# A change to a kernel

A Trainium2 kernel in raw Bass. Each change is traced through the code before it is run; then its result is given, and at the end why.

## The inputs

From the reference program:

~~~python
D_MODEL = 2048
BATCH = 1
SEQ = 256
DEPTH = 2
N_MIXERS = 2
HGRN_EXPAND = 128
HGRN_HEADS = D_MODEL // HGRN_EXPAND
HGRN_F_DIM = HGRN_HEADS * HGRN_EXPAND
HGRN_I_DIM = D_MODEL
HGRN_HEAD_I = HGRN_I_DIM // HGRN_HEADS
CHUNK = 64
CONV_WIDTH = 3
D_FF = 5632
EPS = 1e-6
N_HGRN = (DEPTH + 1) // 2
N_SC = DEPTH // 2
kernel_name = "hgrn2_shortconv_interleaved_trunk"
_drawn_inputs = setup_inputs
def setup_inputs(seed: int = 0) -> dict:
    key = jax.random.key(seed)
    ks = jax.random.split(key, 16)
    f32 = jnp.float32
    def w(k, shape, fan_in):
        return jax.random.normal(k, shape, f32) * (fan_in ** -0.5)
    def gain(k, shape):
        return 1.0 + 0.02 * jax.random.normal(k, shape, f32)
    return {
        "x": jax.random.normal(ks[0], (BATCH, SEQ, D_MODEL), f32),
        "norm_mix": gain(ks[1], (DEPTH, D_MODEL)),
        "norm_ffn": gain(ks[2], (DEPTH, D_MODEL)),
        "hgrn_w_in": w(ks[3], (N_HGRN, D_MODEL, 2 * HGRN_F_DIM + 2 * HGRN_I_DIM), D_MODEL),
        "hgrn_lb_table": 0.1 * jax.random.normal(ks[4], (DEPTH + 1, HGRN_F_DIM), f32),
        "hgrn_out_norm": gain(ks[5], (N_HGRN, HGRN_I_DIM)),
        "hgrn_w_out": w(ks[6], (N_HGRN, HGRN_I_DIM, D_MODEL), HGRN_I_DIM),
        "sc_w_in": w(ks[7], (N_SC, D_MODEL, 3 * D_MODEL), D_MODEL),
        "sc_conv": w(ks[8], (N_SC, CONV_WIDTH, D_MODEL), CONV_WIDTH),
        "sc_w_out": w(ks[9], (N_SC, D_MODEL, D_MODEL), D_MODEL),
        "ffn_w_up": w(ks[10], (DEPTH, D_MODEL, 2 * D_FF), D_MODEL),
        "ffn_conv": w(ks[11], (DEPTH, CONV_WIDTH, 2 * D_FF), CONV_WIDTH),
        "ffn_w_down": w(ks[12], (DEPTH, D_FF, D_MODEL), D_FF),
        "final_norm": gain(ks[13], (D_MODEL,)),
    }
def setup_inputs(seed=0):
    import zlib
    import numpy as np
    out = dict(_drawn_inputs(seed))
    spreads = {}
    factors = {'hgrn_lb_table': 7.612, 'hgrn_out_norm': 3.49, 'final_norm': 7.726, 'norm_ffn': 5.137}
    for name, (base, spread) in spreads.items():
        noise = np.random.default_rng([zlib.crc32(name.encode()), seed]).standard_normal(out[name].shape)
        drawn = base * np.exp(spread * noise) if base else spread * noise
        out[name] = __import__('jax').numpy.asarray(drawn.astype(out[name].dtype))
    for name, factor in factors.items():
        out[name] = (out[name] * factor).astype(out[name].dtype)
    return out
~~~

## The kernel

This version passes the check below. Parts that the changes do not touch are left out, as marked.

~~~python
from contextlib import ExitStack
import concourse.bass as bass
from concourse import mybir
F32 = mybir.dt.float32
F32R = mybir.dt.float32r
U8 = mybir.dt.uint8
ALU = mybir.AluOpType
ACT = mybir.ActivationFunctionType
P = 128
D = 2048
T = 256
FF = 5632
TAPS = 3
EPS = 1e-6
DT = D // P
FT = FF // P
HEADS = 16
TG = 4
GC = TG * P
KC = 2
KW = 4
TW = 2
GW = TW * P
RING = 4
STAGES = 2
SETS = 2
RUN = 2
LEVELS = [1, 2, 4, 8, 16, 32, 64, 128]
HALF = P // 2
MASKS = (2 + len(LEVELS) - 1) * P
NORM_MIX, NORM_FFN, LB, OUT_NORM = 0, 2 * DT, 4 * DT, 7 * DT
SC_CONV = 8 * DT
FFN_CONV = SC_CONV + TAPS * DT
FFN_ROWS = 2 * TAPS * 2 * FT
PARS = FFN_CONV + FFN_ROWS
class Phase:
    def __init__(self, before, n, groups, k_tiles, scales=0, corrects=True, parts=2):
        self.n, self.groups, self.cpg, self.parts = n, groups, k_tiles // KC, parts
        self.cpi, self.api = groups * self.cpg, groups * parts
        self.scales, self.corrections = scales, self.api if corrects else 0
        self.c0 = before.c0 + before.n * before.cpi if before else 0
        self.a0 = before.a0 + before.n * before.api if before else 0
        self.scaled0 = before.scaled0 + before.n * before.scales if before else 0
        self.corr0 = before.corr0 + before.n * before.corrections if before else 0
        assert self.cpi % RING == 0 and self.c0 % RING == 0 and self.api % SETS == 0
    def steps(self, first, g):
        if self.parts == 1:
            order = [(0, k) for k in range(self.cpg)]
        elif first and g == 0 and self.cpg == 8:
            order = [(0, 0), (0, 1), (1, 0), (0, 2), (1, 1), (0, 3), (1, 2), (1, 3)]
        else:
            order = [(part, k) for part in range(2) for k in range(self.cpg // 2)]
        last = self.cpg // self.parts - 1
        return [(part, k, k == 0, k == last) for part, k in order]
HGRN_IN = Phase(None, 4, 4, DT, scales=3)
HGRN_OUT = Phase(HGRN_IN, 2, 2, DT)
UP0 = Phase(HGRN_OUT, 11, 2, DT, scales=2)
DOWN0 = Phase(UP0, 2, 2, FT, corrects=False)
SC_IN = Phase(DOWN0, 2, 6, DT, scales=6)
SC_OUT = Phase(SC_IN, 2, 2, DT, corrects=False)
UP1 = Phase(SC_OUT, 11, 2, DT, scales=2)
DOWN1 = Phase(UP1, 2, 2, FT, corrects=False, parts=1)
CHUNKS = DOWN1.c0 + DOWN1.n * DOWN1.cpi
S_X = [0, 2, 3, 4]
S_PAR, S_CONV_PAR = 1, 5
CONV_PAR_AT = 3
X_EARLY = 2
X_LOADED_BEFORE = {1: 1, 3: 2, 4: 3}
X_LATE = {0: 2, 2: 3}
SQUARES_AT = [1, 3, 4, 5]
SQUARES_BY = [4, 8, 16, 24, 32]
S_RS_HGRN = S_CONV_PAR + 1
S_HGRN = S_RS_HGRN + 1
LEVEL, OUTPUT = range(2)
PLAN = [(2, LEVEL, -1), (4, LEVEL, 0), (5, LEVEL, 1), (7, LEVEL, 2), (8, LEVEL, 3), (10, LEVEL, 4),
        (12, LEVEL, 5), (13, LEVEL, 6), (15, LEVEL, 7), (18, OUTPUT, 0)]
V_GROUP = 2
LEAD = 2
HGRN_STAGES = len(PLAN)
RS_AT = 6
LATE_RS_AT = 8
S_RS_OUT = S_HGRN + HGRN_STAGES * HGRN_IN.n
S_RS_UP0, S_RS_SC, S_RS_UP1, S_H = (S_RS_OUT + n for n in (1, 2, 3, 4))
TURN_H_AT = [6, 9, 12, 15]
def loop(e, phase, body, peel_last=False):
    body(0, True)
    end = phase.n - peel_last
    if end > 2:
        with e.Fori(1, end) as i:
            body(i, False)
    elif end == 2:
        body(1, False)
    if peel_last:
        body(phase.n - 1, False)
def trunk(nc, x, norm_mix, norm_ffn, hgrn_w_in, hgrn_lb_table, hgrn_out_norm, hgrn_w_out, sc_w_in, sc_conv,
          sc_w_out, ffn_w_up, ffn_conv, ffn_w_down, final_norm, identity, level_masks, out):
    with ExitStack() as ctx:
        def sb(name, shape, dt=F32):
            return ctx.enter_context(nc.sbuf_tensor(name, shape, dt))
        def sem(name):
            return ctx.enter_context(nc.semaphore(name))
        with nc.sbuf_tensor("act", [P, FT, 2, T], F32R) as act:
# ... lines 103 to 105 left out
        def scratch(name, shape, dt=F32):
            return scratch_at.enter_context(nc.sbuf_tensor(name, shape, dt))
# ... lines 108 to 148 left out
        acc = ctx.enter_context(nc.psum_tensor("acc", [P, SETS, TW, 2 * T], F32))
        side = ctx.enter_context(nc.psum_tensor("side", [P, STAGES, TG * T], F32))
# ... lines 151 to 195 left out
        def mirrored(tokens):
            return tokens[..., ::-1]
        def at(i, per, first):
            return i * per + first
        def rows_of(phase, w, k, part, col):
            if phase.parts == 1:
                return w[k * KC * P:(k + 1) * KC * P, bass.ds(col, GC)].rearrange("(k p) n -> p k n", p=P)
            return w[k * KW * P:(k + 1) * KW * P, bass.ds(col + part * GW, GW)].rearrange("(k p) n -> p k n", p=P)
        def raw_slot(phase, c):
            if phase.parts == 1:
                return raw[:, c % RING].rearrange("p a n -> p (a n)").rearrange("p (k n) -> p k n", k=KC)
            return raw[:, c % RING]
        @block.sync
        def _(sp):
            def stream(phase, w, column):
                def body(i, first):
                    for g in range(phase.groups):
                        for kk, (part, k, _, _) in enumerate(phase.steps(first, g)):
                            c = phase.c0 + g * phase.cpg + kk
                            if first and phase is HGRN_IN and g == 0 and kk in X_LOADED_BEFORE:
                                load_x(X_LOADED_BEFORE[kk])
                                if X_LOADED_BEFORE[kk] == DT // TG - 1:
                                    load_late_parameters()
                            sp.wait_ge(lo_ready, at(i, phase.cpi, c + 1))
                            sp.sem_inc(loads_begun, 1)
                            sp.dma_start(raw_slot(phase, c), rows_of(phase, w, k, part, column(i, g))) \
                                .then_inc(w_loaded[c % RING], 16)
                loop(sp, phase, body)
            def load_x(g):
                sp.dma_start(x_tok[:, :, g * GC:(g + 1) * GC],
                             x[0, :, g * GC:(g + 1) * GC].rearrange("(b p) n -> p b n", p=P)).then_inc(x_loaded[g], 16)
            def load_late_parameters():
                sp.dma_start(rows[0:TAPS * DT, 1, :], sc_conv.rearrange("l a (t p) -> (l a t) p", p=P)) \
                    .then_inc(conv_rows_loaded, 16)
                fc = ffn_conv.rearrange("l a (t p) -> (l a t) p", p=P)
                sp.dma_start(rows[:, 2:6, :], fc[0:4 * P, :].rearrange("(t p) n -> p t n", p=P)) \
                    .then_inc(conv_rows_loaded, 16)
                sp.dma_start(rows[0:FFN_ROWS - 4 * P, 6, :], fc[4 * P:FFN_ROWS, :]).then_inc(conv_rows_loaded, 16)
                sp.dma_start(masks[:], level_masks).then_inc(masks_loaded, 16)
            load_x(0)
            sp.wait_ge(rows_loaded, 16 * 4)
            stream(HGRN_IN, hgrn_w_in[0], lambda i, g: i * GC + [D, 0, 2 * D, 3 * D][g])
            stream(HGRN_OUT, hgrn_w_out[0], lambda i, g: i * (2 * GC) + g * GC)
            stream(UP0, ffn_w_up[0], lambda i, g: i * GC + g * FF)
            stream(DOWN0, ffn_w_down[0], lambda i, g: i * (2 * GC) + g * GC)
            stream(SC_IN, sc_w_in[0], lambda i, g: i * (2 * GC) + (g // 3) * GC + [D, 2 * D, 0][g % 3])
            stream(SC_OUT, sc_w_out[0], lambda i, g: i * (2 * GC) + g * GC)
            stream(UP1, ffn_w_up[1], lambda i, g: i * GC + g * FF)
            stream(DOWN1, ffn_w_down[1], lambda i, g: i * (2 * GC) + g * GC)
            y = out[0].rearrange("(b p) n -> p b n", p=P)
            for n in (2, 0, 3, 1):
                sp.wait_ge(*((y_scaled, n + 1) if n < 2 else (y_tok_ready, n - 1)))
                sp.dma_start(y[:, :, n * GC:(n + 1) * GC], y_tok[:, :, n * GC:(n + 1) * GC]).then_inc(y_stored, 16)
            sp.wait_ge(y_stored, 16 * (DT // TG))
        @block.gpsimd
        def _(pool):
            for t in (ones, sq_acc, pad):
                nc.gpsimd.memset(t[:], 1.0 if t is ones else 0.0).then_inc(inits, 1)
            nc.gpsimd.memset(a_diag[:], 0.0).then_inc(inits, 1)
        @block.scalar
        def _(act_e):
# ... lines 257 to 262 left out
            def split(i, phase, c):
                act_e.wait_ge(w_loaded[c % RING], at(i, 4 * phase.cpi, 16 * (c // RING + 1)))
                act_e.wait_ge(hi_used, at(i, phase.cpi, c + 1))
                nc.scalar.activation(w_parts[:, c % RING, :, 0, :], raw[:, c % RING], ACT.Copy).then_inc(hi_ready, 1)
            def correction(i, phase, g, part, c):
                done = hi_used if phase is HGRN_IN and g == V_GROUP else lo_used
                act_e.wait_ge(done, at(i, phase.cpi, c + 1 + RING))
                a = g * phase.parts + part
                act_e.wait_ge(acc_free, at(i, phase.api, phase.a0 + a + SETS))
                if phase is HGRN_IN and g == V_GROUP:
                    for b in range(T // P):
                        o = nc.scalar.activation(corr[:, b, :], acc[:, a % SETS, b, T:], ACT.Copy,
                                                 scale=rs[:, T + b:T + b + 1])
                else:
                    o = nc.scalar.activation(corr[:], acc[:, a % SETS, :, T:], ACT.Copy)
                o.then_inc(corr_ready, 1)
            def phase_of(phase, pieces, peel_last=False):
                def body(i, first):
                    for g in range(phase.groups):
                        for kk, (part, _, _, ends) in enumerate(phase.steps(first, g)):
                            c = phase.c0 + g * phase.cpg + kk
                            last = isinstance(i, int) and i * phase.cpi + c + RING >= CHUNKS
                            if not last:
                                split(i, phase, c + RING)
                            if ends and phase.corrections:
                                correction(i, phase, g, part, c)
                            pieces(i, first, g, kk)
                loop(act_e, phase, body, peel_last)
            def take_x(g):
                act_e.wait_ge(stage_done, S_X[g] + 1)
                nc.scalar.activation(h[:, g * TG:(g + 1) * TG, :],
                                     side[:, S_X[g] % STAGES].rearrange("p (j t) -> p j t", j=TG), ACT.Copy) \
                    .then_inc(h_ready, 1)
                act_e.wait_ge(h_ready, g + 1)
            def root(n, width=T):
                act_e.wait_ge(var_ready, n + 1)
                nc.scalar.activation(std[:, 0:width], std[:, 0:width], ACT.Sqrt).then_inc(std_ready, 1)
            def high_parts(tile, weight, n=TG):
                for j in range(n):
                    o = nc.scalar.activation(xn[:, bass.ds(tile + j, 1), 0, :], h[:, bass.ds(tile + j, 1), :],
                                             ACT.Copy, scale=par[:, bass.ds(weight + tile + j, 1)])
                o.then_inc(xhi_ready, 1)
            def residual(i, r, part, tile, weight):
                act_e.wait_ge(h_ready, at(i, 4, r + part + 1))
                high_parts(tile + part * TW, weight, TW)
                nc.scalar.activation(ta[:, part * TW:(part + 1) * TW, :], h[:, bass.ds(tile + part * TW, TW), :],
                                     ACT.Square).then_inc(sq_ready, 1)
            def residual_phase(phase, r0, weight, rs_n=None, carry=None):
                def pieces(i, first, g, kk):
                    if carry and first:
                        carry(g, kk)
                    if rs_n is not None and first and (g, kk) == (0, RS_AT):
                        root(rs_n)
                    part, _, _, ends = phase.steps(first, g)[kk]
                    tile = i * (2 * TG) + g * TG
                    if rs_n is not None and kk == phase.cpg - 1:
                        for part in range(phase.parts):
                            residual(i, r0 + g * phase.parts, part, tile, weight)
                    elif rs_n is None and ends:
                        residual(i, r0 + g * phase.parts, part, tile, weight)
                phase_of(phase, pieces)
            def up_phase(phase, n, rs_n):
                def pieces(i, first, g, kk):
                    if first and (g, kk) == (0, RS_AT):
                        root(rs_n)
                    if (g, kk) == (1, 2):
                        act_e.wait_ge(conv_ready, at(i, 1, n + 1))
                        nc.scalar.activation(ta[:], ta[:], ACT.Silu).then_inc(silu_ready, 1)
                phase_of(phase, pieces)
            act_e.wait_ge(inits, 1)
            nc.scalar.activation(std[:, 0:1], ones[:, 0:1], ACT.Copy)
            for g in range(X_EARLY):
# ... lines 335 to 337 left out
                high_parts(g * TG, NORM_MIX)
                split(0, HGRN_IN, 2 * g)
                split(0, HGRN_IN, 2 * g + 1)
                if g == 0:
                    act_e.wait_ge(lb_max_ready, 1)
                    nc.scalar.activation(lb_exp[:], lb_exp[:], ACT.Exp).then_inc(lb_exp_ready, 1)
            def output_steps(i, g, kk):
                if (g, kk) == (0, 0):
                    act_e.wait_ge(scaled_ready, at(i, HGRN_IN.scales, 3))
                    nc.scalar.activation(tb[:], ta[:], ACT.Sigmoid).then_inc(gate_sig, 1)
                if (g, kk) == (0, 3):
                    act_e.wait_ge(stage_free, at(i, HGRN_STAGES, S_HGRN + HGRN_STAGES + STAGES))
                    nc.scalar.activation(qh[:], o_sb[:], ACT.Square).then_inc(sq_ready, 1)
            def hgrn(i, first, g, kk):
# ... lines 352 to 354 left out
                if first and g == 0 and kk in SQUARES_AT:
# ... lines 356 to 358 left out
                    nc.scalar.activation([ta, tb][n % 2][:], h[:, n * TG:(n + 1) * TG, :], ACT.Square) \
                        .then_inc(sq_ready, 1)
                if first and (g, kk) == (0, HGRN_IN.cpg - 1):
                    root(0, T + 2)
                if first and g == 1 and kk % 2 == 1:
# ... lines 364 to 367 left out
                if (g, kk) in ((1, 0), (2, 0)):
                    act_e.wait_ge(scaled_ready, at(i, HGRN_IN.scales, g))
                    nc.scalar.activation(tb[:], ta[:], ACT.Sigmoid).then_inc(gate_sig, 1)
                if not first:
                    output_steps(i - 1, g, kk)
            phase_of(HGRN_IN, hgrn)
            residual_phase(HGRN_OUT, 4, NORM_FFN, rs_n=1, carry=lambda g, kk: output_steps(HGRN_IN.n - 1, g, kk))
            up_phase(UP0, 0, 2)
            residual_phase(DOWN0, 12, NORM_MIX + DT)
            def sc(i, first, g, kk):
                if first and (g, kk) == (0, RS_AT):
                    root(3)
            phase_of(SC_IN, sc)
            residual_phase(SC_OUT, 20, NORM_FFN + DT)
            up_phase(UP1, UP0.n, 4)
            def final(i, first, g, kk):
                if first and (g, kk) == (0, 0):
                    act_e.wait_ge(lo_used, DOWN1.c0 + RING)
                    act_e.dma_start(final_w[:], final_norm.partition_broadcast(P)).then_inc(final_w_loaded, 16)
                    nc.scalar.activation(std[:, 0:1], ones[:, 0:1], ACT.Sqrt)
                if kk == DOWN1.cpg - 1:
                    n = i * DOWN1.groups + g
                    for b in range(T // P):
                        act_e.wait_ge(sum_ready, n * (T // P) + b + 1)
                        nc.scalar.activation(ta[:, 2 * b:2 * b + 2, :].rearrange("p j t -> p (j t)"),
                                             h_tok[:, b, n * GC:(n + 1) * GC], ACT.Square,
                                             accum_out=sq_tok[:, n, b:b + 1]).then_inc(sq_tok_ready, 1)
            phase_of(DOWN1, final, peel_last=True)
            act_e.wait_ge(var_ready, 6)
            nc.scalar.activation(std[:, 0:T // P], std[:, 0:T // P], ACT.Sqrt).then_inc(std_ready, 1)
# ... lines 398 to 405 left out
        def _(dve):
            v = nc.vector
            links = [0, 0, 0]
            def link(ins, i):
                links[2] += 1
                ins.then_inc(chain, 1)
                dve.wait_ge(chain, at(i, links[1], links[0] + links[2]))
            def mark(ins):
                links[2] += 1
                return ins.then_inc(chain, 1)
            def await_mark(i):
                dve.wait_ge(chain, at(i, links[1], links[0] + links[2]))
            def phase_of(phase, pieces, peel_last=False, ahead=None, into=None):
                def body(i, first):
                    links[2] = 0
                    for g in range(phase.groups):
                        for kk, (part, _, _, ends) in enumerate(phase.steps(first, g)):
                            c = phase.c0 + g * phase.cpg + kk
                            last = isinstance(i, int) and i * phase.cpi + c + RING >= CHUNKS
                            if ahead:
                                ahead(i, g, kk)
                            if not last:
                                split(i, phase, c + RING)
                            if ends and phase.corrections:
# ... lines 430 to 438 left out
            def split(i, phase, c):
                dve.wait_ge(hi_ready, at(i, phase.cpi, c + 1))
                dve.wait_ge(lo_used, at(i, phase.cpi, c + 1))
                v.tensor_tensor(w_parts[:, c % RING, :, 1, :], raw[:, c % RING],
                                w_parts[:, c % RING, :, 0, :].bitcast(F32), ALU.subtract).then_inc(lo_ready, 1)
            once_steps = [0]
            def then(ins):
                once_steps[0] += 1
                ins.then_inc(once_chain, 1)
                dve.wait_ge(once_chain, once_steps[0])
            def rms(n, stage, width=T):
                dve.wait_ge(stage_done, stage + 1)
                v.memset(sq_acc[:], 0.0)
                v.tensor_scalar(std[:, 0:width], side[:, stage % STAGES, 0:width], 1.0 / D, EPS, ALU.mult, ALU.add) \
                    .then_inc(var_ready, 1)
                dve.wait_ge(var_ready, n + 1)
                v.sem_inc(stage_free, 1)
                dve.wait_ge(std_ready, n + 1)
                then(v.reciprocal(rs[:, 0:width], std[:, 0:width]))
            def corrected(i, phase, g, part, dst):
                a = g * phase.parts + part
                dve.wait_ge(corr_ready, at(i, phase.corrections, phase.corr0 + a + 1))
                if phase is HGRN_IN and g == V_GROUP:
                    for b in range(T // P):
                        o = v.scalar_tensor_tensor(
                            out=vt[:, part * TW:(part + 1) * TW, b, :],
                            in0=acc[:, a % SETS, b, 0:T].rearrange("p (c d) -> p c d", d=P), scalar=rs[:, T + b:T + b + 1],
                            in1=corr[:, b, :].rearrange("p (c d) -> p c d", d=P), op0=ALU.mult, op1=ALU.add)
                else:
                    o = v.tensor_tensor(dst[:, part * TW:(part + 1) * TW, :], acc[:, a % SETS, :, 0:T],
                                        corr[:], ALU.add)
                o.then_inc(acc_free, 1)
            def await_corrected(i, phase, g):
                dve.wait_ge(acc_free, at(i, phase.api, phase.a0 + (g + 1) * phase.parts + SETS))
            def scaled(i, phase, g, n, dst):
                await_corrected(i, phase, g)
                v.tensor_tensor(dst, dst, rs[:, None, 0:T].to_broadcast([P, TG, T]), ALU.mult) \
                    .then_inc(scaled_ready, 1)
            def await_scaled(i, phase, n):
                dve.wait_ge(scaled_ready, at(i, phase.scales, phase.scaled0 + n + 1))
            def add_squares(i, per, n, sums, src):
                dve.wait_ge(sq_ready, at(i, per, n + 1))
                dve.wait_ge(sq_sum, at(i, per, sums))
                v.tensor_tensor(sq_acc[:], sq_acc[:], src, ALU.add).then_inc(sq_sum, 1)
            def low_parts(i, per, r, tile, weight, n=TG):
                dve.wait_ge(xhi_ready, at(i, per, r + 1))
                for j in range(n):
                    o = v.scalar_tensor_tensor(out=xn[:, bass.ds(tile + j, 1), 1, :], in0=h[:, bass.ds(tile + j, 1), :],
                                               scalar=par[:, bass.ds(weight + tile + j, 1)],
                                               in1=xn[:, bass.ds(tile + j, 1), 0, :].bitcast(F32),
                                               op0=ALU.mult, op1=ALU.subtract)
                o.then_inc(xn_ready, 1)
            def split_act(i, tile, src):
                dst = act[:, bass.ds(tile, TG), :, :]
                link(v.tensor_copy(dst[:, :, 0, :], src), i)
                v.tensor_tensor(dst[:, :, 1, :], src, dst[:, :, 0, :].bitcast(F32), ALU.subtract).then_inc(act_ready, 1)
            late = [0, 0]
            carried = []
            def convolve(link, dst, column, step, tiles=range(TG)):
                for tap in reversed(range(TAPS)):
                    for j in tiles:
                        w = par[:, bass.ds(column + tap * step + j, 1)]
                        src = pad[:, j, tap:tap + T]
                        if tap == TAPS - 1:
                            o = v.tensor_scalar(dst[:, j, :], src, w, None, ALU.mult)
                        else:
                            o = v.scalar_tensor_tensor(out=dst[:, j, :], in0=src, scalar=w, in1=dst[:, j, :],
                                                       op0=ALU.mult, op1=ALU.add)
# ... lines 507 to 509 left out
            def normed(i, phase, r, sq, part, tile, weight):
                low_parts(i, 4, r + part, tile + part * TW, weight, TW)
                add_squares(i, 4, sq + part, sq + part, ta[:, part * TW:(part + 1) * TW, :])
            def residual_phase(phase, r0, sq0, weight, rs_n=None, rs_stage=None):
                carry = carried.pop() if carried else None
                def pieces(i, first, g, kk):
                    if carry and first:
                        carry(g, kk)
                    if rs_n is not None and first and (g, kk) == (0, RS_AT):
                        rms(rs_n, rs_stage)
                    part, _, _, ends = phase.steps(first, g)[kk]
                    tile = i * (2 * TG) + g * TG
                    r, sq = (n0 + g * phase.parts for n0 in (r0, sq0))
                    if rs_n is not None and kk == phase.cpg - 1:
                        await_corrected(i, phase, g)
                        link(v.tensor_tensor(tb[:], tb[:], rs[:, None, 0:T].to_broadcast([P, TG, T]), ALU.mult), i)
# ... lines 526 to 528 left out
                        for part in range(phase.parts):
                            dve.wait_ge(h_ready, at(i, 4, r + part + 1))
                            normed(i, phase, r, sq, part, tile, weight)
                    elif rs_n is None and ends:
                        a = g * phase.parts + part
                        c = phase.c0 + g * phase.cpg + kk
                        dst = h[:, bass.ds(tile + part * TW, TW), :]
                        dve.wait_ge(lo_used, at(i, phase.cpi, c + 1 + RING))
# ... lines 537 to 542 left out
            def up_phase(phase, n, rs_n, rs_stage, conv):
                late_links = 7
                late_base = late[0]
                def late_steps(i, g, kk):
                    def late_link(ins):
                        late[1] += 1
                        ins.then_inc(late_chain, 1)
                        dve.wait_ge(late_chain, at(i, late_links, late_base + late[1]))
# ... lines 551 to 561 left out
                    elif kk == 3:
                        late_link(v.tensor_copy(act[:, bass.ds(i * TG, TG), 0, :], tb[:]))
                    else:
                        dst = act[:, bass.ds(i * TG, TG), :, :]
                        v.tensor_tensor(dst[:, :, 1, :], tb[:], dst[:, :, 0, :].bitcast(F32), ALU.subtract) \
                            .then_inc(act_ready, 1)
                        assert late[1] == late_links
                def pieces(i, first, g, kk):
                    if first and (g, kk) == (0, RS_AT):
                        rms(rs_n, rs_stage)
                    if not first:
                        late_steps(i - 1, g, kk)
                    if kk == phase.cpg - 1:
                        scaled(i, phase, g, g, pad[:, :, TAPS - 1:])
                    if (g, kk) == (1, 0):
                        await_scaled(i, phase, 0)
                        convolve(lambda ins: link(ins, i), ta, conv + i * TG, 2 * FT, (0, 1))
                    if (g, kk) == (1, 1):
                        convolve(lambda ins: link(ins, i), ta, conv + i * TG, 2 * FT, (2, 3)).then_inc(conv_ready, 1)
# ... lines 581 to 583 left out
            def lower_bound():
                table = par[:, LB:LB + 3 * HEADS].rearrange("p (r h) -> p r h", r=3)
                then(v.tensor_tensor(lb_max[:], table[:, 0], table[:, 1], ALU.max))
                then(v.tensor_tensor(lb_max[:], lb_max[:], table[:, 2], ALU.max))
                v.tensor_tensor(lb_exp[:], table, lb_max[:, None, :].to_broadcast([P, 3, HEADS]), ALU.subtract) \
                    .then_inc(lb_max_ready, 1)
            def lower_bound_rest():
                dve.wait_ge(lb_exp_ready, 1)
                then(v.tensor_tensor(lb_max[:], lb_exp[:, 0], lb_exp[:, 1], ALU.add))
                then(v.tensor_tensor(lb_max[:], lb_max[:], lb_exp[:, 2], ALU.add))
                then(v.reciprocal(lb_max[:], lb_max[:]))
                then(v.tensor_tensor(lb[:], lb_exp[:, 0], lb_max[:], ALU.mult))
                then(v.tensor_scalar(one_less_lb[:], lb[:], -1.0, 1.0, ALU.mult, ALU.add))
# ... lines 597 to 599 left out
            def x_taken(g):
                dve.wait_ge(h_ready, g + 1)
                v.sem_inc(stage_free, 1)
# ... lines 603 to 609 left out
            for g in range(X_EARLY):
                if g:
                    x_taken(g)
                low_parts(0, 0, g, g * TG, NORM_MIX)
                split(0, HGRN_IN, 2 * g)
                split(0, HGRN_IN, 2 * g + 1)
                if g == 0:
                    lower_bound_rest()
            last = HGRN_IN.cpg - 1
            def halves(t, n):
                return t.rearrange("p j (b z n) -> p (j b) z n", z=2, n=n)
            def keys(t, b, n):
                block = t[:, :, b * P:(b + 1) * P]
                return (mirrored(block) if b else block).rearrange("p j (w z n) -> p j w z n", z=2, n=n)[:, :, :, b]
            def level_operands(i, m):
                n = LEVELS[m]
# ... lines 626 to 634 left out
                for b in range(T // P):
                    if n == 1:
                        o = v.tensor_copy(k_to[:, :, :, b], keys(kh, b, n))
                    else:
                        o = v.tensor_tensor(k_to[:, :, :, b], keys(kh, b, n), keys(suf, b, n), ALU.mult)
                o.then_inc(qk_ready, 1)
                if n == 1:
                    v.memset(su[:, :, 1], 1.0)
                    mark(v.tensor_copy(su[:, :, 0], pre[:, :, 1]))
                else:
                    dve.wait_ge(qk_ready, at(i, 1 + len(LEVELS), m + 2))
                    shape = [P, TG * T // (2 * n), n]
                    mark(v.tensor_tensor(su[:, :, 0], su[:, :, 0], pre[:, :, 1, n - 1:n].to_broadcast(shape),
                                         ALU.mult))
            def prefixes(i, m):
                n = LEVELS[m]
                pre = halves(fpre[:], n)
                shape = [P, TG * T // (2 * n), n]
                await_mark(i)
                mark(v.tensor_tensor(pre[:, :, 1], pre[:, :, 1], pre[:, :, 0, n - 1:n].to_broadcast(shape), ALU.mult))
            def take_stage(i, stage):
# ... lines 656 to 666 left out
                elif LEVELS[m] < P:
# ... lines 668 to 670 left out
                    o = v.copy_predicated(
                        a_diag[:].rearrange("p j b (w z n) -> p j (b w) z n", z=2, n=n)[:, :, :, 1],
                        mask[:, None].to_broadcast([P, TG, P // n, n]),
                        src[:, 0:TG * P].rearrange("p (j w n) -> p j w n", j=TG, n=n))
                else:
                    o = v.tensor_copy(a_off[:], src[:, 0:TG * P].rearrange("p (j t) -> p j t", j=TG))
                o.then_inc(stage_free, 1)
            def output_steps(i, g, kk):
                late_links = 4
                def late_link(ins):
                    late[1] += 1
                    ins.then_inc(late_chain, 1)
                    dve.wait_ge(late_chain, at(i, late_links, late[1]))
# ... lines 684 to 708 left out
            def last_take(i, g, kk):
                for stage, (after, what, _) in enumerate(PLAN):
                    if what == LEVEL and g * HGRN_IN.cpg + kk - 2 * HGRN_IN.cpg == after + 2:
                        dve.wait_ge(stage_free, at(i, HGRN_STAGES, S_HGRN + stage + 1 + STAGES))
            def hgrn(i, first, g, kk):
                n = g * HGRN_IN.cpg + kk - 2 * HGRN_IN.cpg
                if first and g == 0 and kk in X_LATE:
                    x_taken(X_LATE[kk])
                    low_parts(0, 0, X_LATE[kk], X_LATE[kk] * TG, NORM_MIX)
                if first and g == 0 and kk in SQUARES_AT:
                    n_sq = SQUARES_AT.index(kk)
                    dve.wait_ge(sq_ready, n_sq + 1)
                    src = [ta, tb][n_sq % 2]
                    then(v.tensor_tensor(sq_acc[:], sq_acc[:], src[:, 0:2, :], ALU.add))
                    then(v.tensor_tensor(sq_acc[:], sq_acc[:], src[:, 2:4, :], ALU.add))
                    if n_sq == DT // TG - 1:
                        then(v.tensor_copy(sq_mirror[:], mirrored(sq_acc[:, :, P:])))
                    v.sem_inc(sq_sum, 1)
                if first and (g, kk) == (0, CONV_PAR_AT):
                    dve.wait_ge(stage_done, S_CONV_PAR + 1)
                    from_psum = side[:, S_CONV_PAR % STAGES]
                    v.tensor_copy(par[:, SC_CONV:FFN_CONV], from_psum[:, 0:TAPS * DT])
                    v.tensor_copy(par[:, FFN_CONV:PARS], from_psum[:, P:P + FFN_ROWS]).then_inc(par_ready, 1)
                    dve.wait_ge(par_ready, 2)
                    v.sem_inc(stage_free, 1)
                if first and (g, kk) == (0, last):
                    rms(0, S_RS_HGRN, T + 2)
                for stage, (after, _, _) in enumerate(PLAN):
                    if n == after + 1:
                        take_stage(i, stage)
                if kk == last and g != V_GROUP:
                    scaled(i, HGRN_IN, g, min(g, V_GROUP), ta[:])
                if first and (g, kk) == (1, 0):
                    dve.wait_ge(inits, 4)
                    dve.wait_ge(masks_loaded, 16)
                if (g, kk) == (1, 0):
                    dve.wait_ge(gate_sig, at(i, 3, 1))
                    for j in range(TG):
                        c = bass.ds(i * TG + j, 1)
                        o = v.tensor_scalar(fpre[:, j, :], tb[:, j, :], one_less_lb[:, c], lb[:, c], ALU.mult, ALU.add)
                    link(o, i)
                    v.tensor_scalar(kh[:], fpre[:], -1.0, 1.0, ALU.mult, ALU.add)
                    v.tensor_scalar(kl[:, 1], mirrored(fpre[:, :, P:]), -1.0, 1.0, ALU.mult, ALU.add)
                for after, what, m in PLAN:
                    if what == LEVEL and 0 <= m < len(LEVELS) - 1 and n == after - LEAD + 1:
                        prefixes(i, m)
                if not first:
                    output_steps(i - 1, g, kk)
                if n == 0:
                    dve.wait_ge(gate_sig, at(i, 3, 2))
                    v.scalar_tensor_tensor(out=qh[:], in0=ta[:], scalar=float(P) ** -0.5, in1=tb[:],
                                           op0=ALU.mult, op1=ALU.mult).then_inc(qk_ready, 1)
                    dve.wait_ge(qk_ready, at(i, 1 + len(LEVELS), 1))
                for after, what, m in PLAN:
                    if what == LEVEL and m >= 0 and n == after - LEAD:
                        level_operands(i, m)
            phase_of(HGRN_IN, hgrn, ahead=last_take, into=lambda g: ta)
            late[0] += 4 * HGRN_IN.n
            carried.append(lambda g, kk: output_steps(HGRN_IN.n - 1, g, kk))
            residual_phase(HGRN_OUT, 4, 8, NORM_FFN, 1, S_RS_OUT)
            up_phase(UP0, 0, 2, S_RS_UP0, FFN_CONV)
            residual_phase(DOWN0, 12, 16, NORM_MIX + DT)
            def sc(i, first, g, kk):
                if first and (g, kk) == (0, RS_AT):
                    rms(3, S_RS_SC)
                tile = i * (2 * TG) + (g // 3) * TG
                if g % 3 == 2 and kk == 0:
                    link(convolve(lambda ins: link(ins, i), tb, SC_CONV + tile, DT), i)
                if kk != last:
                    return
                if g % 3 == 0:
                    scaled(i, SC_IN, g, g, ta[:])
                elif g % 3 == 1:
                    u = pad[:, :, TAPS - 1:]
                    scaled(i, SC_IN, g, g, u)
                    await_scaled(i, SC_IN, g)
                    link(v.tensor_tensor(u, u, ta[:], ALU.mult), i)
                else:
                    scaled(i, SC_IN, g, g, ta[:])
                    await_scaled(i, SC_IN, g)
                    link(v.tensor_tensor(tb[:], ta[:], tb[:], ALU.mult), i)
                    split_act(i, tile, tb[:])
            phase_of(SC_IN, sc, into=lambda g: pad[:, :, TAPS - 1:] if g % 3 == 1 else ta)
            residual_phase(SC_OUT, 20, 24, NORM_FFN + DT)
            up_phase(UP1, UP0.n, 4, S_RS_UP1, FFN_CONV + TAPS * 2 * FT)
            carry = carried.pop()
            def final(i, first, g, kk):
                n = i * DOWN1.groups + g
                cols = slice(n * GC, (n + 1) * GC)
                if first:
                    carry(g, kk)
                if first and g == 0 and kk - 1 in TURN_H_AT:
                    m = TURN_H_AT.index(kk - 1)
                    dve.wait_ge(stage_done, S_H + m + 1)
                    v.tensor_copy(h_tok[:, :, m * GC:(m + 1) * GC],
                                  side[:, (S_H + m) % STAGES].rearrange("p (b n) -> p b n", b=T // P)) \
                        .then_inc(h_turned, 1)
                    dve.wait_ge(h_turned, m + 1)
                    v.sem_inc(stage_free, 1)
                if (n, kk) == (DT // TG - 1, RING):
                    dve.wait_ge(sq_tok_ready, n * (T // P))
                    then(v.tensor_tensor(sq_part[:], sq_tok[:, 0], sq_tok[:, 1], ALU.add))
                    then(v.tensor_tensor(sq_part[:], sq_part[:], sq_tok[:, 2], ALU.add))
                    then(v.tensor_scalar(sq_part[:], sq_part[:], 1.0 / D, EPS, ALU.mult, ALU.add))
                if kk != DOWN1.cpg - 1:
                    return
                dve.wait_ge(hi_used, DOWN1.c0 + (n + 1) * DOWN1.cpg + RING)
                for b in range(T // P):
                    v.tensor_tensor(h_tok[:, b, cols], h_tok[:, b, cols], acc[:, g % SETS, b, :], ALU.add) \
                        .then_inc(sum_ready, 1)
                if n == 0:
                    dve.wait_ge(final_w_loaded, 16)
                for b in range(T // P if n < DT // TG - 1 else 1):
                    dve.wait_ge(sum_ready, n * (T // P) + b + 1)
                    if b == T // P - 1:
                        v.sem_inc(acc_free, 1)
                    v.tensor_tensor(y_tok[:, b, cols], h_tok[:, b, cols], final_w[:, cols], ALU.mult) \
                        .then_inc(y_ready, 1)
            phase_of(DOWN1, final, True)
            dve.wait_ge(sq_tok_ready, DT // TG * (T // P))
            v.scalar_tensor_tensor(out=std[:, 0:T // P], in0=sq_tok[:, DT // TG - 1], scalar=1.0 / D, in1=sq_part[:],
                                   op0=ALU.mult, op1=ALU.add).then_inc(var_ready, 1)
            dve.wait_ge(std_ready, 6)
            v.reciprocal(rs[:, 0:T // P], std[:, 0:T // P]).then_inc(y_scale, 1)
            dve.wait_ge(y_scale, 1)
            dve.wait_ge(y_ready, DT // TG * (T // P) - 1)
            for n in range(2, DT // TG):
                cols = slice(n * GC, (n + 1) * GC)
                for b in range(T // P):
                    if (n, b) == (DT // TG - 1, T // P - 1):
                        o = v.scalar_tensor_tensor(out=y_tok[:, b, cols], in0=h_tok[:, b, cols], scalar=rs[:, b:b + 1],
                                                   in1=final_w[:, cols], op0=ALU.mult, op1=ALU.mult)
                    else:
                        o = v.tensor_scalar(y_tok[:, b, cols], y_tok[:, b, cols], rs[:, b:b + 1], None, ALU.mult)
                o.then_inc(y_tok_ready, 1)
        @block.tensor
        def _(pe):
            mm = nc.tensor.matmul
            def stage(s, steps, i=0, per=0):
                pe.wait_ge(stage_free, at(i, per, s + 1))
                for step in steps:
                    o = step(side[:, s % STAGES])
                o.then_inc(stage_done, 1)
            def turn(src, column, n=P):
                return lambda to: nc.tensor.transpose(to[:, column:column + n], src, ident[0:n, 0:n])
            def token_sums(column):
                blocks = (sq_acc[:, :, 0:P], sq_mirror[:])
                return [lambda to, b=b, j=j: mm(to[:, column + b:column + b + 1], blocks[b][:, j],
                                                ones[:, 0:1], start=(j == 0), stop=(j == 1))
                        for b in range(T // P) for j in range(2)]
            def sum_squares(n, s, tokens_too=False):
                pe.wait_ge(sq_sum, SQUARES_BY[n])
                stage(s, [lambda to, j=j: mm(to[:, 0:T], ones[:], sq_acc[:, j, :], start=(j == 0), stop=(j == 1))
                          for j in range(2)] + (token_sums(T) if tokens_too else []))
            def feature_highs(to, c, src, k, begin):
                w = w_parts[:, c % RING]
                for q in range(KW):
                    for j in range(TW):
                        o = mm(to[:, j, :], w[:, q, 0, j * P:(j + 1) * P],
                               src[:, k * KW + q, :, :].rearrange("p n t -> p (n t)"), start=begin and q == 0,
                               stop=False, skip_group_check=True)
                o.then_inc(hi_used, 1)
            def feature_lows(to, c, src, k, end):
                w = w_parts[:, c % RING]
                for q in range(KW):
                    for j in range(TW):
                        o = mm(to[:, j, T:], w[:, q, 1, j * P:(j + 1) * P], src[:, k * KW + q, 0, :], start=False,
                               stop=end and q == KW - 1, skip_group_check=True)
                o.then_inc(lo_used, 1)
            def x_block(src, t, n, b):
                return x_mirror[:, t, n] if b else src[:, t, n, 0:P]
            def token_boths(to, c, src, k, begin):
                w = w_parts[:, c % RING]
                for q in range(KW):
                    for b in range(T // P):
                        o = mm(to[:, b, :], x_block(src, k * KW + q, 0, b), w[:, q].rearrange("p n d -> p (n d)"),
                               start=begin and q == 0, stop=False, skip_group_check=True)
                o.then_inc(lo_used, 1)
            def token_highs(to, c, src, k, end):
                w = w_parts[:, c % RING]
                for q in range(KW):
                    for b in range(T // P):
                        o = mm(to[:, b, T:], x_block(src, k * KW + q, 1, b), w[:, q, 0, :], start=False,
                               stop=end and q == KW - 1, skip_group_check=True)
                o.then_inc(hi_used, 1)
            def wide_tokens(to, c, src, k, begin, end):
                w = w_parts[:, c % RING]
                for q in range(KC):
                    t = k * KC + q
                    hi, lo = (w[:, 2 * q:2 * q + 2, n, :] for n in range(2))
                    for b in range(T // P):
                        x_hi, x_lo = (src[:, t, n, b * P:(b + 1) * P] for n in range(2))
                        bank = to[:, b, :]
                        mm(bank, x_hi, hi, start=begin and q == 0, stop=False)
                        low = mm(bank, x_hi, lo, start=False, stop=False)
                        high = mm(bank, x_lo, hi, start=False, stop=end and q == KC - 1)
                low.then_inc(lo_used, 1)
                high.then_inc(hi_used, 1)
            def phase_of(phase, src, ready, ready0, per=1, rs=None, pieces=None, carry=None, rs_at=(0, RS_AT)):
                def between(i, first, g, kk):
                    if carry and first:
                        carry(g, kk)
                    if first and rs and (g, kk) == rs_at:
                        sum_squares(*rs)
                    if pieces:
                        pieces(i, first, g, kk)
                def body(i, first):
                    for g in range(phase.groups):
                        seen = 0
                        steps = phase.steps(first, g)
                        run = 1 if phase is DOWN1 else RUN
                        for k0 in range(0, phase.cpg, run):
                            chunks = []
                            for kk in range(k0, k0 + run):
                                part, k, begin, end = steps[kk]
                                c = phase.c0 + g * phase.cpg + kk
                                a = g * phase.parts + part
                                if begin:
                                    pe.wait_ge(acc_free, at(i, phase.api, phase.a0 + a + 1))
                                need = k + 1 if phase.parts == 2 else k * KC // TG + 1
                                if first and g == 0 and need > seen:
                                    pe.wait_ge(ready, ready0 + need * per)
                                    seen = need
                                pe.wait_ge(hi_ready, at(i, phase.cpi, c + 1))
                                to = acc[:, a % SETS]
                                if phase is DOWN1:
                                    pe.wait_ge(lo_ready, at(i, phase.cpi, c + 1 + RING))
                                    wide_tokens(to, c, src, k, begin, end)
                                elif phase is HGRN_IN and g == V_GROUP:
                                    if first and part == 0:
                                        pe.wait_ge(mirror_ready, k + 1)
                                    pe.wait_ge(lo_ready, at(i, phase.cpi, c + 1 + RING))
                                    token_boths(to, c, src, k, begin)
                                else:
                                    feature_highs(to, c, src, k, begin)
                                chunks.append((c, to, k, end))
                            if phase is DOWN1:
                                between(i, first, g, k0)
                                continue
                            for kk in range(k0, k0 + run - 1):
                                between(i, first, g, kk)
                            for c, to, k, end in chunks:
                                if phase is HGRN_IN and g == V_GROUP:
                                    token_highs(to, c, src, k, end)
                                else:
                                    pe.wait_ge(lo_ready, at(i, phase.cpi, c + 1 + RING))
                                    feature_lows(to, c, src, k, end)
                            between(i, first, g, k0 + run - 1)
                loop(pe, phase, body)
            pe.sem_inc(hi_used, RING)
            pe.sem_inc(lo_used, RING)
            pe.wait_ge(ident_loaded, 16)
            def turn_x(g):
                pe.wait_ge(x_loaded[g], 16)
                stage(S_X[g], [turn(x_tok[:, b, (g * TG + j) * P:(g * TG + j + 1) * P], j * T + b * P)
                               for j in range(TG) for b in range(T // P)])
            turn_x(0)
            pe.wait_ge(rows_loaded, 16 * 4)
            stage(S_PAR, [turn(rows[:, 0, :], 0)])
            turn_x(1)
            pe.wait_ge(inits, 3)
            def output(i, g, kk):
                if (g, kk) != (0, 2):
                    return
                pe.wait_ge(acc_free, at(i, HGRN_IN.api, (V_GROUP + 1) * HGRN_IN.parts + SETS))
                pe.wait_ge(stage_free, at(i, HGRN_STAGES, S_HGRN + HGRN_STAGES - 1 + STAGES))
                steps = []
                for j in range(TG):
                    for b, a, col, begin, end in ((0, a_diag[:, j, 0], 0, j % 2 == 0, True),
                                                  (0, a_off[:, j], P, False, False),
                                                  (1, a_diag[:, j, 1], P, False, True)):
                        steps.append(lambda to, j=j, b=b, a=a, col=col, begin=begin, end=end: mm(
                            to[:, j * T + col:j * T + col + P], vt[:, j, b], a, start=begin, stop=end,
                            skip_group_check=True))
                stage(S_HGRN + HGRN_STAGES - 1, steps, i, HGRN_STAGES)
            def hgrn(i, first, g, kk):
                if first and g == 0 and kk in X_LATE:
                    turn_x(X_LATE[kk])
                if first and (g, kk) == (0, CONV_PAR_AT):
                    pe.wait_ge(conv_rows_loaded, 16 * 3)
                    stage(S_CONV_PAR, [turn(rows[0:TAPS * DT, 1, :], 0, TAPS * DT)] +
                          [turn(rows[:, 2 + t, :], (1 + t) * P) for t in range(4)] +
                          [turn(rows[0:FFN_ROWS - 4 * P, 6, :], 5 * P, FFN_ROWS - 4 * P)])
                if not first:
                    output(i - 1, g, kk)
                n = g * HGRN_IN.cpg + kk - 2 * HGRN_IN.cpg
                for s, (after, what, m) in enumerate(PLAN):
                    if n != after or what == OUTPUT:
                        continue
                    if what == LEVEL:
                        pe.wait_ge(qk_ready, at(i, 1 + len(LEVELS), m + 2))
                        if m < 0:
                            steps = [lambda to, j=j, b=b: mm(to[:, (2 * j + b) * P:(2 * j + b + 1) * P],
                                                             kl[:, 1, j] if b else kh[:, j, 0:P], qh[:, j, b * P:(b + 1) * P],
                                                             start=True, stop=True)
                                     for j in range(TG) for b in range(2)]
                        else:
                            steps = [lambda to, j=j: mm(to[:, j * P:(j + 1) * P], kl[:, m % 2, j], ql[:, m % 2, j],
                                                        start=True, stop=True) for j in range(TG)]
                    stage(S_HGRN + s, steps, i, HGRN_STAGES)
            G = DT // TG
            phase_of(HGRN_IN, xn, xn_ready, 0, 1, (0, S_RS_HGRN, True), hgrn, rs_at=divmod(LATE_RS_AT, HGRN_IN.cpg))
            phase_of(HGRN_OUT, act, act_ready, 0, 1, (1, S_RS_OUT), carry=lambda g, kk: output(HGRN_IN.n - 1, g, kk))
            phase_of(UP0, xn, xn_ready, G, 2, (2, S_RS_UP0))
            phase_of(DOWN0, act, act_ready, G)
            phase_of(SC_IN, xn, xn_ready, 3 * G, 2, (3, S_RS_SC))
            phase_of(SC_OUT, act, act_ready, G + UP0.n)
            phase_of(UP1, xn, xn_ready, 5 * G, 2, (4, S_RS_UP1))
            def turn_h(g, kk):
                if g == 0 and kk in TURN_H_AT:
                    n = TURN_H_AT.index(kk)
                    pe.wait_ge(h_ready, 7 * G)
                    stage(S_H + n, [turn(h[:, n * TG + j, b * P:(b + 1) * P], (b * TG + j) * P)
                                    for b in range(T // P) for j in range(TG)])
            phase_of(DOWN1, act, act_ready, 2 * G + UP0.n, carry=turn_h)
_INS = ["x", "norm_mix", "norm_ffn", "hgrn_w_in", "hgrn_lb_table", "hgrn_out_norm", "hgrn_w_out", "sc_w_in",
        "sc_conv", "sc_w_out", "ffn_w_up", "ffn_conv", "ffn_w_down", "final_norm"]
def kernel(**inputs):
    import numpy as np
    import concourse.bacc as bacc
    from concourse.bass_utils import run_bass_kernel_spmd
    nc = bacc.Bacc("TRN2", target_bir_lowering=False, num_devices=1)
    arrays = {f"in_{name}": np.ascontiguousarray(inputs[name]) for name in _INS}
    s, t = np.arange(P)[:, None], np.arange(P)[None, :]
    pairs = [((s // (2 * n) == t // (2 * n)) & (s // n % 2 == 0))[:, np.arange(P) // n % 2 == 1] for n in LEVELS[:-1]]
    arrays["in_identity"] = np.eye(P, dtype=np.float32)
    arrays["in_level_masks"] = np.concatenate([m[::turn] for m in [s == t] + pairs for turn in (1, -1)],
                                              axis=1).astype(np.uint8)
    args = [nc.dram_tensor(k, a.shape, mybir.dt.from_np(a.dtype), kind="ExternalInput").ap() for k, a in arrays.items()]
    args.append(nc.dram_tensor("out", (1, T, D), F32, kind="ExternalOutput").ap())
    trunk(nc, *args)
    return run_bass_kernel_spmd(nc, [arrays], core_ids=[0]).results[0]["out"]
~~~

## The check

Each version is built for the chip and then run in the instruction-level simulator with its race detector on. The run must end, and the outputs must be finite and agree with the reference within bounds. A version can fail by a data race, a semaphore race, a deadlock, NaN or inf, wrong values, a read of memory that it has not written, or a refusal by the build. The simulator fills memory that was never written with NaN and refuses most reads of bytes that still belong to an earlier tile.

## Change 1, to the kernel above

~~~diff
--- before.py
+++ after.py
@@ -916,7 +916,7 @@
                     for g in range(phase.groups):
                         seen = 0
                         steps = phase.steps(first, g)
-                        run = 1 if phase is DOWN1 else RUN
+                        run = 1 if phase is DOWN1 else 2 * RUN if phase.cpg == 8 and phase is not HGRN_IN else RUN
                         for k0 in range(0, phase.cpg, run):
                             chunks = []
                             for kk in range(k0, k0 + run):
~~~

### Trace

1. One hunk, in the tensor block's `body`. `run` becomes 4 (`2 * RUN`) for phases with `cpg == 8` other than HGRN_IN: HGRN_OUT, UP0, SC_IN, SC_OUT and UP1. HGRN_IN and DOWN0 (cpg 22) keep 2; DOWN1 keeps 1. No shape or buffer changes. The order of highs, lows and `between` calls moves, and with it waits on `hi_ready`, `lo_ready`, `acc_free`, `ready` and `stage_free`, and increments of `hi_used` and `lo_used`.

2. Divisibility: 8 / 4 gives k0 = 0 and 4, so `steps[kk]` stays in range. The new order is highs 0..3, between 0, 1, 2, lows 0..3, between 3; then the same for 4..7.

3. Can a run of four highs starve on RING = 4? Highs of c..c+3 need `hi_ready` c+4. ACT's split of c+3 needs `hi_used` for chunk c-1 and the load, which needs `lo_ready` for chunk c-1. DVE's split of c-1 needs lows of c-5. All belong to earlier runs, so a full ring suffices here.

4. Is the high slot overwritten while DVE still reads it? ACT's split of c+4 waits `w_loaded`; SP loads that slot only after `lo_ready` covers chunk c, which is DVE's read finishing. `lo_ready`'s starting count is not in the printed lines, but PE's `c + 1 + RING` fits a start of 4. The overwrite is ordered.

5. Accumulators in a first trip: order (0,0),(0,1),(1,0),(0,2) opens both sets before any low. The wait for part 1 is `acc_free` for the previous group's part 1, whose matmuls precede this run. DVE's `corrected` at the previous kk = 7 supplies it, so PE's own lows are not needed.

6. The `ready` wait in HGRN_OUT's first run: k = 0, 1, 0, 2, so need = 3 of `act_ready`. HGRN_IN's blocks 0..2 get their output steps during iterations 1..3, so three are due without block 3. The increment is in left-out lines of `output_steps`.

7. What does `between` do inside HGRN_OUT's first run? `carry` is `output(HGRN_IN.n - 1, g, kk)`, active at (0, 2). Formerly the order was highs 0,1, between 0, lows 0,1, between 1, highs 2,3, between 2. Now between 2 runs before the lows of chunk 0.

8. `output(3, 0, 2)` waits `stage_free` at `S_HGRN + HGRN_STAGES - 1 + STAGES` plus 3 * 10. S_HGRN = 7, so 7 + 9 + 2 + 30 = 48. With the two initial credits that `stage`'s `s + 1` implies, 48 means stages 0..45 are all freed; stage 45 is PLAN entry 8, (15, LEVEL, 7), of iteration 3.

9. Who frees stage 45? `take_stage` copies it to `a_off` with `.then_inc(stage_free, 1)`. In DVE's `hgrn`, takes occur when `n == after + 1`, here 16, but n = g * 8 + kk - 16 ends at 15. So this take cannot come from HGRN_IN's last iteration. For iteration 3 it must come from the carried `output_steps(HGRN_IN.n - 1, ...)` inside HGRN_OUT's pieces. Its body is partly left out, but its call position is settled by DVE's `phase_of`.

10. In DVE's `phase_of`, at kk = 0, `split(i, phase, c + RING)` precedes the left-out lines where pieces must run. HGRN_OUT.c0 = 4 * 32 = 128, so the call is split(0, HGRN_OUT, 132), waiting `lo_used` >= 133. PE gave 4 initially and one per HGRN_IN chunk (V_GROUP through `token_boths`), 132 in all. The 133rd comes from `feature_lows` of chunk 128.

11. That closes a cycle. PE stands in `output` waiting for `stage_free` 48, before lows of chunk 128. DVE stands in split(132) waiting for those lows, before the take that gives 48. Might another engine supply either count? Only PE's matmuls increment `lo_used` after the start, and every printed `stage_free` increment is DVE's. ACT only waits on it. HGRN_IN escapes since its run stays 2, with lows 0,1 ahead of `output`.

12. Remaining places: the sum of squares at (0, 6) moves ahead of lows 4..7, but its `sq_sum` counts come from earlier phases, while HGRN_OUT's needs squares from output block 3, already behind the cycle. UP0, SC_IN, SC_OUT and UP1 come after it.

13. The finding does not depend on timing: in HGRN_OUT's first group PE and DVE wait on each other whatever the speeds. No race or wrong value is met before this in the unchanged HGRN_IN. The forecast is a deadlock.

Verdict before the run: it deadlocks (chance of passing: 3 in 100).

### Result

The version deadlocked.

~~~text
DeadlockException: Deadlock detected!
simulate(): machine quiescent with 8 timeline(s) still parked — deadlock:
  Core 0: DVE waits for PE, PE waits for DVE.
  The program has branches, so an instruction said to be still to come may never run.
  Core 0: DVE is stuck at I-4728 (TensorTensor, kernel.py:442): lo_used (Sem116) is 132 and must be >= 133. PE I-8773 (Matmult, kernel.py:875) would add 1, but comes 20 instructions after I-8752, where PE is stuck; 399 more instructions would add to it.
  Core 0: PE is stuck at I-8752 (EventSemaphore, just before kernel.py:980): stage_free (Sem121) is 47 and must be >= 48. DVE I-4729 (TensorCopy, kernel.py:676) would add 1, but comes 1 instruction after I-4728, where DVE is stuck; 9 more instructions would add to it.
  Core 0: PL is stuck at I-15870 (EventSemaphore, just after kernel.py:254): barrier_Pool_Activation_PE_DVE_SP_gather (Sem96) is 0 and must be >= 4. SP I-15867 (Drain, just after kernel.py:248) would add 1, but comes 861 instructions after I-479, where SP is stuck; 3 more instructions would add to it.
  Core 0: ACT is stuck at I-2345 (Activation, kernel.py:350): stage_free (Sem121) is 47 and must be >= 49. DVE I-4729 (TensorCopy, kernel.py:676) would add 1, but comes 1 instruction after I-4728, where DVE is stuck; 9 more instructions would add to it.
  Core 0: SP is stuck at I-479 (EventSemaphore, just before kernel.py:221): lo_ready (Sem114) is 136 and must be >= 137. DVE I-4728 (TensorTensor, kernel.py:
~~~

## Trying a fix

Step 11 found it: DVE I-4728 is the split of chunk 132, `lo_used` 132 against 133; PE I-8752 is `output`'s wait, `stage_free` 47 against 48. Carried output must follow lows 0..3. At (0, 6), `sum_squares` likely hits the same slip against lows 4..7.

~~~diff
--- before.py
+++ after.py
@@ -1009,5 +1009,6 @@
             G = DT // TG
             phase_of(HGRN_IN, xn, xn_ready, 0, 1, (0, S_RS_HGRN, True), hgrn, rs_at=divmod(LATE_RS_AT, HGRN_IN.cpg))
-            phase_of(HGRN_OUT, act, act_ready, 0, 1, (1, S_RS_OUT), carry=lambda g, kk: output(HGRN_IN.n - 1, g, kk))
+            phase_of(HGRN_OUT, act, act_ready, 0, 1, (1, S_RS_OUT),
+                     carry=lambda g, kk: output(HGRN_IN.n - 1, g, kk - 1), rs_at=(0, RS_AT + 1))
             phase_of(UP0, xn, xn_ready, G, 2, (2, S_RS_UP0))
             phase_of(DOWN0, act, act_ready, G)
~~~

HGRN_OUT keeps runs of four. Its output now comes at (0, 3), after lows 0..3, whose `lo_ready` DVE gave in HGRN_IN. The sum comes at (0, 7), after lows 4..7, so DVE can add the last squares; its `rms` at (0, 6) then waits only for PE work that no longer needs it. Stage order and counts stay. The risk is a dependence in the left-out lines of `output_steps`, though the original order bounds where they can wait. Chance of passing: 89 in 100.

The patched version passed the check.

The run confirms that PE and DVE get past both places with runs of four; it was not run on a chip. This cures the cycle. Moving the sum to (0, 7) guessed at left-out lines, is not proven needed, and gives up issuing it ahead of lows 4..7. "must follow lows 0..3" is too wide: the lows of chunk 128 suffice. "waits only for PE work" is false: `rms` also waits `std_ready` from ACT.

## Why change 1 failed

A wait placed between a run's highs and its lows may not need an increment that another engine gives only after one of those lows. The rule comes from program order on each engine: DVE's `split` at a step precedes that step's pieces, and in HGRN_OUT PE gives `lo_used` only in the lows. With `run` 2, the lows of chunks 128 and 129 preceded `output`.

A chip would hang too: both waits are program semaphores, each needing an increment placed after the other engine's wait. The printed code and the message together settle this, since the call that makes the take is in left-out lines; the Trainium skill's page on debugging hangs lists an unsatisfiable set of semaphore waits as a cause.

The trace in hindsight. The forecast was right. Steps 8 to 11 decided it, and the message bears them out. Step 12 holds where it says HGRN_OUT's sum "needs squares from output block 3": that sum is n = 1 and waits `SQUARES_BY[1]` = 8, which are four counts from x and one for each of the four output blocks, since the residual squares of HGRN_OUT begin at `sq0` = 8. Step 5 is too wide where it has `corrected` at kk = 7 supply the accumulators: SC_IN follows DOWN0, whose groups end at kk = 21, and UP1 follows SC_OUT, and both of those earlier phases have `corrects=False` and never call `corrected`; this does not touch the cycle. Steps 6 and 9 leaned on the left-out `output_steps`, and step 10 on the left-out end of DVE's `phase_of`; the message settles the place of the take after the split. That all five phases bear a run of 4, HGRN_OUT with its `output` and sum moved, is settled for the simulator by the patched version. No run shows whether the sum would also have closed a cycle at (0, 6).

To carry over. When a change batches more chunks before their release, check each wait placed inside the batch: its producer must not first need a release that the batch now postpones, especially where work carried over from the previous phase is interleaved.
